# A change to a kernel

A Trainium2 kernel in raw Bass. Each change is traced through the code before it is run; then its result is given, and at the end why.

## The inputs

From the reference program:

~~~python
D_MODEL = 1024
BATCH = 1
SEQ = 256
DEPTH = 2
N_MIXERS = 2
N_HGRN_LAYERS = (DEPTH + 1) // 2
N_DSA_LAYERS = DEPTH // 2
HGRN_EXPAND = 128
HGRN_HEADS = D_MODEL // HGRN_EXPAND
HGRN_DK = HGRN_EXPAND
HGRN_DV = D_MODEL // HGRN_HEADS
HGRN_CHUNK = 32
ATT_HEADS = 16
ATT_HEAD_DIM = D_MODEL // ATT_HEADS
ATT_KV_HEADS = 2
ATT_GROUP = ATT_HEADS // ATT_KV_HEADS
IDX_HEADS = 8
IDX_HEAD_DIM = 64
TOPK_MAX = 256
Q_BLOCK = 128
DSA_SPLITS = (ATT_HEADS * ATT_HEAD_DIM, ATT_KV_HEADS * ATT_HEAD_DIM, ATT_KV_HEADS * ATT_HEAD_DIM,
              IDX_HEADS * IDX_HEAD_DIM, IDX_HEAD_DIM, IDX_HEADS)
DSA_IN_WIDTH = sum(DSA_SPLITS)
REL_BUCKETS = 32
REL_MAX_DIST = 128
D_FF = 2816
CONV_WIDTH = 3
EPS = 1e-6
NEG_BIG = -1e30
TINY = 1e-30
N_EVEN = (DEPTH + 1) // 2
N_ODD = DEPTH // 2
N_NORMS = 6
D_FF_2 = ((8 * D_MODEL // 3 + 127) // 128) * 128
FFN_RES = 0.5
SB_HEADS = 8
SB_HEAD_DIM = 64
SB_WIDTH = SB_HEADS * SB_HEAD_DIM
SB_BLOCK = 128
CONV_CH = D_MODEL // 2
def setup_inputs(seed=0):
    out = dict(first_inputs(seed))
    for name, value in second_inputs(seed + 1).items():
        if name != "x":
            out[name + "_2"] = value
    return out
def setup_inputs(seed=0):
    import zlib
    import numpy as np
    out = dict(_drawn_inputs(seed))
    spreads = {}
    factors = {'gla_b_gate_2': 8.0}
    for name, (base, spread) in spreads.items():
        noise = np.random.default_rng([zlib.crc32(name.encode()), seed]).standard_normal(out[name].shape)
        drawn = base * np.exp(spread * noise) if base else spread * noise
        out[name] = __import__('jax').numpy.asarray(drawn.astype(out[name].dtype))
    for name, factor in factors.items():
        out[name] = (out[name] * factor).astype(out[name].dtype)
    return out
~~~

## The kernel

This version passes the check below. Parts that the changes do not touch are left out, as marked.

~~~python
from contextlib import ExitStack
import math
import numpy as np
import concourse.bass as bass
from concourse import mybir
F32 = mybir.dt.float32
F32R = mybir.dt.float32r
BF16 = mybir.dt.bfloat16
U8 = mybir.dt.uint8
ALU = mybir.AluOpType
ACT = mybir.ActivationFunctionType
AX_X = mybir.AxisListType.X
P = 128
D = 1024
SEQ = 256
NTB = SEQ // P
NK = D // P
# ... lines 18 to 20 left out
RING = 4
# ... lines 22 to 26 left out
HG_HEADS = 8
GLA_HEADS = 4
ATT_HEADS = 16
IDX_HEADS = 8
# ... lines 31 to 40 stand in the diff
LEVELS = [1, 2, 4, 8, 16, 32, 64]
DISTS = 3 * P
BIAS_ROWS = 16
WARM_HEADS = 3
# ... lines 45 to 50 left out
HGRN_OUT, DSA_OUT, HYB_OUT, GLA_OUT = (2, 3, 0, 1), (0, 1, 2, 3), (0, 1, 2, 3), (1, 2, 3, 0)
FFN_SLOTS = [(2, 3, 0, 1), (0, 1, 2, 3), (2, 3, 0, 1), (0, 1, 2, 3), (2, 3, 0, 1), (1, 2, 3, 0)]
AT_BANKS = [0, 1, 6]
IDENT, CAUSAL, STRICT, TRI, ONES, ONEHOT, ZEROS = 0, 128, 256, 384, 512, 640, 1024
CONST_COLS = ZEROS + 512
def shape_constants():
    c = np.zeros((P, ZEROS), np.float32)
    i = np.arange(P)
    row, col = i[:, None], i[None, :]
    c[:, IDENT:IDENT + P] = np.eye(P)
    c[:, CAUSAL:CAUSAL + P] = np.where(col > row, NEG_BIG, 0.0)
    c[:, STRICT:STRICT + P] = np.where(row >= col, NEG_BIG, 0.0)
    c[:, TRI:TRI + P] = np.where(row >= col, -1.0, 0.0)
# ... lines 64 to 72 left out
    for n, m in enumerate(LEVELS):
        same = row // (2 * m) == col // (2 * m)
        masks[:, n] = same & (row // m % 2 == 0) & (col // m % 2 == 1)
    return c, masks
def group_of(groups, k):
    return next(n for n, g in enumerate(groups) if k in range(NK)[g])
# ... lines 79 to 81 left out
    def __call__(self, sem, more=1):
        self.n[sem] = self.n.get(sem, 0) + more
        return self.n[sem]
class Uses:
# ... lines 86 to 93 left out
    def skip(self, slot, n):
        self.uses[slot] += n
        self.dmas[slot] += 16 * n
def build(nc, A, out):
    with ExitStack() as ctx:
        def sb(name, shape, dt=F32):
            return ctx.enter_context(nc.sbuf_tensor(name, shape, dt))
        def sem(name):
            return ctx.enter_context(nc.semaphore(name))
# ... lines 103 to 116 left out
        ps = ctx.enter_context(nc.psum_tensor("ps", [P, 8, 512], F32))
        bias_dram = nc.dram_tensor("bias_rows", (ATT_HEADS, BIAS_ROWS, DISTS), F32, kind="Internal").ap()
        ident = const[:, IDENT:IDENT + P]
# ... lines 120 to 137 left out
        def words(a, n):
            return arena[:, a:a + n]
# ... lines 140 to 149 left out
        for name, src in [
# ... lines 151 to 157 left out
            ("conv_dw_w_2", A["conv_dw_w_2"].rearrange("l k (c p) -> (l k c) p", p=P)),
# ... lines 159 to 178 left out
        def col(name, i=0):
            c = row_of[name] + i
            return cols[:, c:c + 1]
# ... lines 182 to 216 left out
        gate_log, gate_decay = sem("gate_log"), sem("gate_decay")
        ix_dots, ix_relu, ix_acc = sem("ix_dots"), sem("ix_relu"), sem("ix_acc")
        keys_zeroed = sem("keys_zeroed")
        at_mask, at_bias, at_qk, at_max, at_exp, at_tr, at_pt, at_pv = (
# ... lines 221 to 226 stand in the diff
        block = ctx.enter_context(nc.Block())
        def col_slab(w, c0, n=SLAB):
            return w[:, bass.ds(c0, n)].rearrange("(c p) n -> p c n", p=P)
# ... lines 230 to 266 left out
        def hyb_views():
            return dict(
                q=words(0, 1024).rearrange("p (c t) -> p c t", t=SEQ), k_all=words(1024, 1024),
                k=words(1024, 1024).rearrange("p (c t) -> p c t", t=SEQ),
                gate=words(3072, 1024).rearrange("p (s c t) -> p s c t", s=2, t=SEQ),
# ... lines 272 to 278 stand in the diff
            v = t.rearrange("p (n two m) -> p n two m", two=2, m=m)
            return v[:, :, 0, :], v[:, :, 1, :]
        def turned_chunks(tb, g, base=4):
            a = tb * 2 + g.start % 2
            return ps[:, base + g.start // 2, :].rearrange("p (c t) -> p c t", t=P)[:, a:a + g.stop - g.start, :]
# ... lines 284 to 289 left out
        def _(sp):
            ring = Uses()
            def load(slot, pieces):
                u, _ = ring.take(slot, len(pieces))
                sp.wait_ge(slab_ready[slot], u + 1)
                for dst, src in pieces:
                    sp.dma_start(dst, src).then_inc(raw_full[slot], 16)
            def load_four_columns(w, c0, n):
                with sp.Fori(0, n) as i:
                    for s in range(RING):
                        sp.wait_ge(slab_ready[s], i + (ring.uses[s] + 1))
                        sp.dma_start(raw_cols(s), col_slab(w, i * (RING * SLAB) + (c0 + s * SLAB))).then_inc(raw_full[s], 16)
                for s in range(RING):
                    ring.skip(s, n)
# ... lines 304 to 306 left out
            def fetch_bias(piece):
                p0 = piece * BIAS_ROWS
                skewed = bass.AP(bias_dram.tensor, P - 1 - p0, [[DISTS - 1, BIAS_ROWS], [BIAS_ROWS * DISTS, ATT_HEADS], [1, SEQ]])
                sp.dma_start(bias_x[p0:p0 + BIAS_ROWS, :, :], skewed).then_inc(bias_in, 16)
            def load_ffn_and_bias(f):
# ... lines 312 to 318 left out
                for i in range(2, NF):
# ... lines 320 to 322 left out
                    if i == 2:
                        sp.wait_ge(bias_out, 16)
                        sp.wait_ge(h_ready, 2)
# ... lines 326 to 328 left out
            def load_ffn(f):
# ... lines 330 to 336 left out
                with sp.Fori(0, NF - 2) as i:
                    sp.wait_ge(slab_ready[c], i + (ring.uses[c] + 1))
                    sp.dma_start(raw_cols(c), col_slab(up, i * SLAB + 2 * SLAB)).then_inc(raw_full[c], 16)
                    sp.wait_ge(slab_ready[d], i + (ring.uses[d] + 1))
                    sp.dma_start(raw_cols(d), col_slab(up, i * SLAB + (FF + 2 * SLAB))).then_inc(raw_full[d], 16)
                    sp.wait_ge(slab_ready[a], i + (ring.uses[a] + 1))
                    sp.dma_start(raw_rows(a), row_slab(down, i * SLAB + SLAB)).then_inc(raw_full[a], 16)
                for s in (a, c, d):
                    ring.skip(s, NF - 2)
                load(b, [(raw_rows(b), row_slab(down, (NF - 1) * SLAB))])
            for tb in range(NTB):
                sp.dma_start(h[:, tb, :], A["x"][0, tb * P:tb * P + P, :]).then_inc(x_in[tb], 16)
            for s in range(RING):
                load(s, [(raw_cols(s), col_slab(hgrn_in, D + s * SLAB))])
            for p0, t, k, src in row_src[1:]:
                sp.dma_start(rows[p0:p0 + k, t, :], src).then_inc(rows_in, 16)
            sp.dma_start(const[:, CAUSAL:ZEROS], A["shape_const"][:, CAUSAL:ZEROS]).then_inc(tables_in, 16)
            sp.dma_start(masks_in, A["level_masks"]).then_inc(tables_in, 16)
            sp.dma_start(rel_bias_sb[0:BUCKETS, :], A["rel_bias"]).then_inc(tables_in, 16)
# ... lines 356 to 368 left out
            load(0, [(raw_cols(0, 64 * j, 64), k) for j, k in enumerate([k0, k0, k1, k1])])
# ... lines 370 to 374 left out
            load_out(hyb_out, HYB_OUT, HYB_OUT)
# ... lines 376 to 380 left out
            for j, col0 in enumerate(GLA_REST):
# ... lines 382 to 384 left out
            for tb in range(NTB):
                sp.wait_ge(h_ready, 2 * 11 - 1 + tb)
                sp.dma_start(out[0, tb * P:tb * P + P, :], h[:, tb, :]).then_inc(stored, 16)
            sp.wait_ge(stored, 16 * NTB)
        @block.gpsimd
        def _(pool):
            ring = Uses()
# ... lines 392 to 395 left out
            def low_one(slot):
                u, _ = ring.take(slot)
                low(slot, u)
            def low_four(n):
                with pool.Fori(0, n) as i:
                    for s in range(RING):
                        low(s, i + ring.uses[s])
                for s in range(RING):
                    ring.skip(s, n)
            def ffn_elsewhere(f):
                a, b, c, d = FFN_SLOTS[f]
                ring.skip(a, NF)
                ring.skip(b, 2)
                ring.skip(c, NF - 1)
                ring.skip(d, NF - 1)
# ... lines 411 to 413 left out
            ring.skip(1, 1)
# ... lines 415 to 417 left out
            for s in range(RING):
                ring.skip(s, 1)
# ... lines 420 to 422 left out
            ring.skip(3, 1)
            ffn_elsewhere(0)
            ring.skip(0, 1)
            ring.skip(1, 1)
            low_one(2)
            low_one(3)
            for s, n in enumerate((2, 1, 1, 1)):
                ring.skip(s, n)
            pool.wait_ge(bias_in, 16 * (P // BIAS_ROWS))
            dsa = dsa_views()
            for tb in range(NTB):
# ... lines 434 to 438 left out
                for g in range(0, ATT_HEADS, 4):
                    S = (tb + 1) * P
# ... lines 441 to 443 left out
            for s in (1, 2, 3, 0):
                low_one(s)
            ffn_elsewhere(1)
            ffn_elsewhere(2)
# ... lines 448 to 454 stand in the diff
            ring, want = Uses(), Tally()
            made = [0] * RING
            def link(ins):
                ins.then_inc(act_step, 1)
                act.wait_ge(act_step, want(act_step))
            def high(slot, u, full):
                act.wait_ge(raw_full[slot], full)
                act.wait_ge(slab_used[slot], u + 1)
                act.activation(w_hi[slot][:, :], raw[slot][:, :], ACT.Copy).then_inc(hi_done[slot], 1)
            def high_one(slot, dmas=1):
                high(slot, *ring.take(slot, dmas))
            def high_four(n):
                with act.Fori(0, n) as i:
                    for s in range(RING):
                        high(s, i + ring.uses[s], i * 16 + (ring.dmas[s] + 16))
                for s in range(RING):
                    ring.skip(s, n)
# ... lines 472 to 474 left out
            def evacuate(s, dst, scale=1.0, func=ACT.Copy, bank=None):
                act.wait_ge(slab_used[s], ring.uses[s] + 1)
                ins = act.activation(dst, ps[:, 4 + s if bank is None else bank, :], func, scale=scale).then_inc(proj_free[s], 1)
# ... lines 478 to 481 left out
            def square_half(tb, part, src, scale):
                at = 2 * tb + part
                act.activation(squares[:, part * 512:part * 512 + 512], src, ACT.Square, scale=scale, accum_out=ssq[:, at:at + 1])\
# ... lines 485 to 503 left out
            def square_product(tb, last, half):
                scale = (2.0 if half else 1.0) * D ** -0.5
                act.wait_ge(y_half, want(y_half))
                square_half(tb, 0, ps[:, 2 * tb, :], scale)
                if tb == 0:
                    act.wait_ge(half_done, want(half_done))
                else:
                    act.wait_ge(slab_used[last], ring.uses[last] + 1)
                square_half(tb, 1, ps[:, 2 * tb + 1, :], scale)
                root_of_sum(tb)
            def split_block(tb, groups, gains, base=4):
                before = want(turned, NK // 2) - NK // 2
                for g, gain in zip(groups, gains):
                    act.wait_ge(turned, before + (g.stop + 1) // 2)
                    act.activation(block_chunks(x_hi, tb, g), turned_chunks(tb, g, base), ACT.Copy, scale=gain).then_inc(x_hi_done, 1)
            def split_normed(tb, name, i):
                split_block(tb, EACH, [col(name, i * NK + c) for c in range(NK)])
            def split_first(tb):
                split_block(tb, EACH, [col("attn_norm", c) for c in range(NK)], 4 - 4 * tb)
            def ffn(conv, f_conv, f):
# ... lines 524 to 526 left out
                act.activation(ff_tok[:, 0, :], ps[:, 0, :], ACT.Copy).then_inc(tok_copied, 1)
                high_one(d)
                act.wait_ge(slab_used[b_], ring.uses[b_] + 1)
                act.activation(ff_tok[:, 1, :], ps[:, 2, :], ACT.Copy).then_inc(tok_copied, 1)
                a0, c0, d0 = ring.uses[a], ring.uses[c_] - 1, ring.uses[d] - 1
                ma, mc, md = ring.dmas[a], ring.dmas[c_] - 16, ring.dmas[d] - 16
# ... lines 533 to 539 left out
                def start_gate(b, i, odd):
# ... lines 541 to 543 left out
                    if conv:
                        for g in range(2):
                            c = i * 2 + (row_of["ffn_conv_w"] + f_conv * 132 + 88 + g * 22 + b)
                            cb = i * 2 + (row_of["ffn_conv_b"] + f_conv * 44 + g * 22 + b)
                            ins = act.activation(ff_c[:, b, g, :], bank[:, g * SEQ:g * SEQ + SEQ], ACT.Identity,
                                                 bias=cols[:, bass.ds(cb, 1)], scale=cols[:, bass.ds(c, 1)])
# ... lines 550 to 555 left out
                def first_taps(g, i):
                    for b in range(2):
# ... lines 558 to 560 left out
                        act.activation(ff_c[:, b, g, :], ff_u[:, b, g, :], ACT.Identity, bias=cols[:, bass.ds(cb, 1)],
                                       scale=cols[:, bass.ds(c, 1)]).then_inc(first_tap[g][b], 1)
# ... lines 563 to 575 left out
                def split(b, i, last):
# ... lines 577 to 583 left out
                    act.activation(dst[:, b, :], ff_g[:, b, :], ACT.Copy).then_inc(gt_hi[b], 1)
# ... lines 585 to 633 left out
            act.dma_start(ident, A["shape_const"][:, IDENT:IDENT + P]).then_inc(first_in, 16)
# ... lines 635 to 640 left out
            def columns(a, z, times):
                act.wait_ge(rows_turned, times)
                act.activation(cols[:, a:z], ps[:, 0:2, :].rearrange("p b n -> p (b n)")[:, a:z], ACT.Copy).then_inc(cols_ready, 1)
# ... lines 644 to 670 left out
            for s in range(RING):
                high_one(s)
                act.wait_ge(slab_used[s], ring.uses[s])
# ... lines 674 to 690 left out
            def normed_ffn(f, norm, updates, conv=False, f_conv=0, after_out=True, last=None, half=False, gain=None, first=True):
                a, b_, c_, _ = FFN_SLOTS[f]
# ... lines 693 to 729 left out
            high_one(0, 4)
# ... lines 731 to 738 left out
            act.wait_ge(slab_used[0], ring.uses[0] + 1)
            for j in range(2):
                half = slice(64 * j, 64 * j + 64)
                ins = act.activation(dsa["k"][half, :, j, :], ps[half, 4, :].rearrange("p (g t) -> p g t", t=SEQ), ACT.Copy,
                                     scale=-64 ** -0.5)
# ... lines 744 to 746 left out
            def exps(n):
                S = (n // ATT_HEADS + 1) * P
                act.wait_ge(at_max, n + 1)
                logit = dsa["a"][:, n // 2 % 3, n % 2, 0:S]
                act.activation(logit, logit, ACT.Exp, scale=-1.0,
                               bias=dsa["att_min"][:, n:n + 1], accum_out=dsa["att_sum"][:, n:n + 1]).then_inc(at_exp, 1)
            SPLITS = range(16, 28, 3)
            for n in range(UNITS):
                exps(n)
                if n in SPLITS:
                    high_one((1 + SPLITS.index(n)) % RING)
# ... lines 758 to 769 left out
            high_one(FFN_SLOTS[2][2])
# ... lines 771 to 773 left out
            for l in range(2):
# ... lines 775 to 779 left out
                if l == 0:
                    high_one(2)
                square_h(1, updates)
                split_normed(1, "norm_g_2", l * 6 + 2)
                if l == 1:
                    high_one(2)
                high_one(3)
                fetch_gain(A["norm_g_2"][l, 3])
                if l == 0:
                    hyb = hyb_views()
                    def sigmoid_gate(s, half):
                        evacuate(s, hyb["gate"][:, half, :, :].rearrange("p c t -> p (c t)"), func=ACT.Sigmoid, bank=5)
                    def softplus_logs(pair, pairs=1):
                        heads = range(2 * pair, 2 * (pair + pairs))
                        for hd in heads:
                            act.wait_ge(sb_min, hd + 1)
                            logs = hyb["l"][:, hd % 4, :]
                            link(act.activation(logs, logs, ACT.Exp))
                        for hd in heads:
                            logs = hyb["l"][:, hd % 4, :]
                            act.activation(logs, logs, ACT.Ln, bias=1.0).then_inc(sb_ln, 1)
                    def stick_weights(pair):
                        for hd in (2 * pair, 2 * pair + 1):
# ... lines 803 to 805 left out
                            act.activation(hyb["w"][:, hd % 4, :], ps[:, hd % 4, 0:3 * P], ACT.Exp).then_inc(sb_w, 1)
                    made[2] += 1
                    high_one(2)
                    sigmoid_gate(3, 0)
                    high_one(3)
                    for s in range(2):
                        evacuate(s, hyb["v"][:, s, :], bank=s)
                        high_one(s)
                    evacuate(2, words(0, 512), bank=6)
                    high_one(2)
                    evacuate(3, words(1024, 512), 64 ** -0.5, bank=7)
                    high_one(3)
                    softplus_logs(0)
                    softplus_logs(1)
                    made[0] += 1
                    sigmoid_gate(1, 1)
# ... lines 822 to 827 stand in the diff
                    evacuate(3, words(1536, 512), 64 ** -0.5, bank=7)
# ... lines 829 to 840 stand in the diff
                    preload(ACT.Silu, 155)
                    def conv_high(c):
                        act.wait_ge(cv_silu, c + 1)
                        act.activation(x_hi[:, 4 + c, :], hyb["cs"][:, c, :], ACT.Copy).then_inc(x_hi_done, 1)
                    for c in range(4):
                        act.wait_ge(cv_back, c // 2 + 1)
                        act.activation(hyb["cs"][:, c, :], ps[:, 6 + c // 2, c % 2 * SEQ:c % 2 * SEQ + SEQ], ACT.Silu,
                                       bias=col("conv_ln_b_2", c), scale=col("conv_ln_g_2", c)).then_inc(cv_silu, 1)
# ... lines 849 to 851 left out
                    high_one(FFN_SLOTS[3][0])
                    high_one(FFN_SLOTS[3][1])
                    preload(ACT.Sqrt)
                else:
                    la = gla_views()
                    act.dma_start(w_gate[0:GATE_RANK, :], A["gla_w_gate_2"][0]).then_inc(gate_in, 16)
                    for s in range(2):
                        evacuate(s, la["v"][:, s, :], bank=s)
                        high_one(s)
                    for s in (3, 0, 1, 2):
                        made[s] += 1
                    high_one(2)
                    for c in range(4):
                        act.wait_ge(gate_mm, 1)
                        ins = act.activation(la["x"][:, c * SEQ:c * SEQ + SEQ], ps[:, 2 + c // 2, c % 2 * SEQ:c % 2 * SEQ + SEQ],
                                             ACT.Identity, bias=col("gla_b_gate_2", c))
# ... lines 868 to 870 left out
                    link(act.activation(la["e"], la["e"], ACT.Exp, scale=-1.0))
                    act.activation(la["e"], la["e"], ACT.Ln, bias=1.0).then_inc(gate_ln, 1)
                    high_one(3)
                    act.wait_ge(gate_log, 1)
                    act.activation(la["f"], la["x"], ACT.Exp, scale=1.0 / GLA_TAU).then_inc(gate_decay, 1)
                    for s in range(RING - 1):
                        high_one(s)
                    linear_attention(GLA_HEADS, [(3, 2), (0, 3)], [(1, 0), (2, 1), (3, 2), (0, 3)], EACH,
                                     [col("gla_norm_g_2", c % 2) for c in range(NK)])
                out_last = (HYB_OUT, GLA_OUT)[l][RING - 1]
# ... lines 881 to 890 left out
        def _(dve):
            used, made, want, lows = [0] * RING, [0] * RING, Tally(), Uses()
# ... lines 893 to 900 left out
            def copy_product(s, at, parts=(P, 512), scale=1.0, bank=None):
# ... lines 902 to 905 left out
                dve.tensor_scalar(dst, src, scale, None, ALU.mult).then_inc(proj_free[s], 1)
# ... lines 907 to 925 left out
            def split_block(tb, groups, gains, base=4):
                for g, gain in zip(groups, gains):
                    if g.start % 2 == 0:
                        dve.wait_ge(x_hi_done, want(x_hi_done, 2 // (g.stop - g.start)))
                    dve.scalar_tensor_tensor(block_chunks(x_lo, tb, g), turned_chunks(tb, g, base), gain,
                                             block_chunks(x_hi, tb, g).bitcast(F32), ALU.mult, ALU.subtract).then_inc(x_ready, 1)
            def split_normed(tb, name, i):
                split_block(tb, EACH, [col(name, i * NK + c) for c in range(NK)])
# ... lines 934 to 979 left out
            def low_one(slot):
                u, _ = lows.take(slot)
                dve.wait_ge(hi_done[slot], u + 1)
                dve.tensor_tensor(w_lo[slot][:, :], raw[slot][:, :], w_hi[slot][:, :].bitcast(F32), ALU.subtract)\
                    .then_inc(slab_ready[slot], 1)
            def low_part(slot, part):
                at = slice(part * 1024, part * 1024 + 1024)
                if part == 0:
                    u, _ = lows.take(slot)
# ... lines 989 to 995 left out
            def residual_ffn(f, norm, out_slots, normed=False, first=True):
                a, b_, _, _ = FFN_SLOTS[f]
# ... lines 998 to 1160 left out
            def linear_attention(la, H, dv, groups, gains, value_lows, elsewhere, low_after):
# ... lines 1162 to 1164 left out
                base = want(la_factors, 0)
# ... lines 1166 to 1183 left out
                def next_level(n, g):
                    m = LEVELS[n]
                    dve.wait_ge(la_factors, base + 2 * n + g + 1)
# ... lines 1187 to 1210 left out
                for n in range(H // 2):
                    dve.wait_ge(la_scores, want(la_scores))
                    dve.tensor_tensor(by_head(scores, n), by_head(flat(n), 0),
                                      ident.unsqueeze(1).broadcast_to([P, 4, P]), ALU.mult).then_inc(la_masked, 1)
# ... lines 1215 to 1326 left out
            for tb in range(NTB):
                S = (tb + 1) * P
# ... lines 1329 to 1341 left out
            for tb in range(NTB):
                S = (tb + 1) * P
                score = dsa["score"][:, tb, 0:S]
                diag = dsa["score"][:, tb, S - P:S]
                link(dve.tensor_tensor(diag, diag, const[:, CAUSAL:CAUSAL + P], ALU.add))
                rest, src = dsa["rest"][:, 0:S], score
                for _ in range(TOP_K // 8):
# ... lines 1349 to 1353 left out
                diag = dsa["mask"][:, tb, S - P:S]
                dve.tensor_tensor(diag, diag, const[:, CAUSAL:CAUSAL + P], ALU.subtract).then_inc(at_mask, 1)
            UNITS = NTB * ATT_HEADS
            def logits(n):
                tb, hd = divmod(n, ATT_HEADS)
                S = (tb + 1) * P
# ... lines 1360 to 1368 left out
            def copy_turned(pair):
                S = (pair // (ATT_HEADS // 2) + 1) * P
# ... lines 1371 to 1409 left out
            for l in range(2):
                ffn(False, 0, 2 + 2 * l)
                after_ffn(2 + 2 * l, ("norm_g_2", l * 6 + 2), True, 2 if l == 0 else None)
                if l == 0:
                    hyb = hyb_views()
                    pad = CONV_TAPS - 1
                    dve.memset(hyb["pad"][:, :, 0:pad], 0.0)
                    lows.skip(2, 1)
                    def gated_half(half, u_slot, gate_slot):
# ... lines 1419 to 1421 left out
                        dve.wait_ge(slab_used[u_slot], used[u_slot] + 1)
                        dve.wait_ge(proj_free[gate_slot], made[gate_slot] + 1)
                        dve.tensor_tensor(hyb["pad"][:, 2 * half:2 * half + 2, pad:pad + SEQ],
                                          ps[:, 4, :].rearrange("p (c t) -> p c t", t=SEQ), hyb["gate"][:, half, :, :], ALU.mult)\
# ... lines 1426 to 1432 stand in the diff
                                return
                            k, c = taps.pop(0)
                            src, dst, w = hyb["pad"][:, c, k:k + SEQ], hyb["co"][:, c, :], col("conv_dw_w_2", k * 4 + c)
                            before = last_tap.get(c)
                            last_tap[c] = want(cv_tap)
                            if k == 0:
                                dve.tensor_scalar(dst, src, w, col("conv_dw_b_2", c), ALU.mult, ALU.add).then_inc(cv_tap, 1)
                            else:
                                dve.wait_ge(cv_tap, before)
                                dve.scalar_tensor_tensor(dst, src, w, dst, ALU.mult, ALU.add).then_inc(cv_tap, 1)
                    def stick_bound(hd):
# ... lines 1444 to 1446 left out
                        dve.tensor_scalar(hyb["l"][:, hd % 4, :], ps[:, hd % 4, 0:3 * P], SOFTPLUS_EDGE, None, ALU.min)\
                            .then_inc(sb_min, 1)
                    def stick_softplus(hd):
# ... lines 1450 to 1452 left out
                        dve.tensor_tensor(hyb["sp"][:, hd % 4, :], ps[:, hd % 4, 0:3 * P], hyb["l"][:, hd % 4, :], ALU.max)\
# ... lines 1454 to 1462 left out
                    convolve(3)
                    low_one(3)
                    convolve(2)
                    low_one(0)
                    low_one(1)
                    convolve(9)
                    low_one(2)
                    convolve(7)
                    bounds(0)
                    low_one(3)
                    convolve(6)
                    softplus(0)
                    convolve(5)
                    bounds(1)
                    convolve(12)
                    softplus(1)
                    for s in (0, 1):
                        used[s] += 1
                        made[s] += 1
                    convolve(CONV_TAPS * 2 - (3 + 2 + 9 + 7 + 6 + 5 + 12))
# ... lines 1483 to 1503 stand in the diff
                    link(ins)
                    for tb in range(NTB):
                        ins = dve.bn_aggr(ln_mv[:, 2 * tb:2 * tb + 2], ln_stats[:, 6 * tb:6 * tb + 6])
                        if tb == NTB - 1:
                            ins.then_inc(cv_ms, 1)
                    dve.wait_ge(cv_std, 1)
                    link(dve.reciprocal(ln_rstd, ln_std))
# ... lines 1511 to 1516 stand in the diff
                            .then_inc(x_ready, 1)
                    low_one(FFN_SLOTS[3][0])
                    low_one(FFN_SLOTS[3][1])
                else:
# ... lines 1521 to 1531 left out
                    copy_product(3, 0, scale=P ** -0.5)
                    copy_product(0, 512, scale=P ** -0.5)
# ... lines 1534 to 1545 left out
                    linear_attention(la, GLA_HEADS, SLAB, EACH, [col("gla_norm_g_2", c % 2) for c in range(NK)], [], [0] * RING,
# ... lines 1547 to 1549 left out
                residual_ffn(3 + 2 * l, ("norm_g_2", l * 6 + 4), (HYB_OUT, GLA_OUT)[l], True, l == 1)
# ... lines 1551 to 1559 left out
        def _(pe):
            used, made, want = [0] * RING, [0] * RING, Tally()
            def three(out_ap, a, b, start, stop):
                (a_hi, a_lo), (b_hi, b_lo) = a, b
                pe.matmul(out_ap, a_hi, b_hi, start=start, stop=False, skip_group_check=True)
                pe.matmul(out_ap, a_hi, b_lo, start=False, stop=False, skip_group_check=True)
                return pe.matmul(out_ap, a_lo, b_hi, start=False, stop=stop, skip_group_check=True)
# ... lines 1567 to 1621 left out
            def keep_warm(n, bank=7):
                z = zeros.bitcast(BF16)
                for _ in range(n):
                    pe.matmul(ps[:, bank, :], z[:, 0:P], z[:, 0:512], start=True, stop=True, skip_group_check=True)
# ... lines 1626 to 1633 left out
            def project_out(slots, need, at={}, ks=range(NK)):
                for tb in range(NTB):
                    for k in ks:
                        s, kk = slots[k // 2], k % 2
                        if (tb, k) in at:
                            at[tb, k]()
                        if tb == 0 and kk == 0:
                            pe.wait_ge(slab_ready[s], used[s] + 2)
                        pe.wait_ge(x_ready, need(tb, k))
                        for half in range(2):
                            ins = three(ps[:, 2 * tb + half, :], acts(k, tb * P, P), weights(s, kk * D + half * 512, 512),
                                        k == 0, k == NK - 1)
                            if k == NK - 1 and half == 0:
                                ins.then_inc(y_half, 1)
                        if tb == 0 and k == NK - 1:
                            ins.then_inc(half_done, 1)
                        if tb == NTB - 1 and kk == 1:
                            ins.then_inc(slab_used[s], 1)
                for s in slots[ks.start // 2:ks.stop // 2]:
                    used[s] += 1
# ... lines 1654 to 1656 left out
            def project_out_turned(slots, groups, warm):
                base = [x_new(len(groups)), x_new(len(groups)), x_new(0)]
# ... lines 1659 to 1662 left out
            def ffn(f, late=False, before_end=lambda: None):
# ... lines 1664 to 1693 left out
                def two_sums(s, bank, a):
                    for k in range(NK):
# ... lines 1696 to 1698 left out
                        ins = pe.matmul(ps[:, bank, 0:SEQ], w_lo[s][:, at:at + P], x_hi[:, k, :], start=False, stop=k == NK - 1,
                                        skip_group_check=True)
# ... lines 1701 to 1773 left out
            def linear_attention(la, H, dv, rest, first):
# ... lines 1775 to 1801 left out
                def outputs(tb, within):
                    for hd in range(H):
# ... lines 1804 to 1806 left out
                        if within:
                            ins = pe.matmul(o, la["scores"][:, n * P:n * P + P], v_of(la, tb, hd, dv),
                                            start=c % 512 == 0, stop=tb == 0,
                                            skip_group_check=True)
                        else:
                            ins = pe.matmul(o, la["cross"][:, hd * P:hd * P + P], v_of(la, 0, hd, dv), start=False, stop=True,
                                            skip_group_check=True)
# ... lines 1814 to 1866 left out
            def index_dots(pair):
                tb = min(pair, 1)
                S = (tb + 1) * P
# ... lines 1870 to 1894 left out
            def queries_keys(pair):
                tb, c = divmod(pair, PAIRS_IN_BLOCK)
                S = (tb + 1) * P
                if pair >= 3:
                    pe.wait_ge(at_max, 2 * (pair - 2))
                pe.matmul(ps[:, AT_BANKS[pair % 3], 0:2 * S].rearrange("p (j s) -> p j s", j=2), dsa["q"][:, c, tb * P:tb * P + P],
                          dsa["k"][:, c // (PAIRS_IN_BLOCK // 2), :, 0:S], start=True, stop=True, skip_group_check=True)\
                    .then_inc(at_qk, 1)
            def turn_probs(pair):
# ... lines 1904 to 1906 left out
                for j in range(2):
                    pe.wait_ge(at_exp, 2 * pair + j + 1)
                    for sb_ in range(tb + 1):
                        at = (j * (tb + 1) + sb_) * P
                        ins = pe.transpose(ps[:, 2 + pair % 2, at:at + P], dsa["a"][:, pair % 3, j, sb_ * P:sb_ * P + P], ident)
                ins.then_inc(at_tr, 1)
            def values(pair):
# ... lines 1914 to 1918 left out
                for j in range(2):
                    hd = 2 * c + j
                    o = ps[:, 4 + hd // 8, hd % 8 * 64:hd % 8 * 64 + 64]
                    for sb_ in range(tb + 1):
                        at = (j * (tb + 1) + sb_) * P
                        ins = pe.matmul(o, dsa["pt"][:, pair % 2, at:at + P], dsa["v"][:, sb_, kv:kv + 64],
                                        start=sb_ == 0, stop=sb_ == tb, skip_group_check=True)
                ins.then_inc(at_pv, 1)
            turned_blocks = want(xn_ready, 0)
            keep_warm(8)
# ... lines 1929 to 1936 left out
            keep_warm(6)
# ... lines 1938 to 1942 left out
            for l in range(2):
                turn_block(0)
                if l == 0:
                    hyb = hyb_views()
# ... lines 1947 to 1960 left out
                    def stick_logits(hd):
                        a, c = hd % 2 * 64, hd // 2
                        q, k = hyb["q"][a:a + 64, c, :], hyb["k"][a:a + 64, c, :]
# ... lines 1964 to 1966 left out
                        pe.matmul(bank[:, 0:SEQ], k[:, 0:P], q, start=True, stop=False, skip_group_check=True)
                        pe.matmul(bank[:, SEQ:SEQ + P], k[:, P:SEQ], q[:, P:SEQ], start=False, stop=False, skip_group_check=True)
                        for c0 in (0, SEQ):
                            ins = pe.matmul(bank[:, c0:c0 + P], ident, const[:, STRICT:STRICT + P], start=False, stop=False,
                                            skip_group_check=True)
                        ins.then_inc(sb_z, 1)
                    def stick_rest(hd):
                        pe.wait_ge(sb_sp, hd + 1)
                        bank, sp_ = ps[:, hd % 4, :], hyb["sp"][:, hd % 4, :]
                        tri, minus = const[:, TRI:TRI + P], const[:, ONES:ONES + P]
                        pe.matmul(bank[:, 0:SEQ], tri, sp_[:, 0:SEQ], start=False, stop=False, skip_group_check=True)
                        pe.matmul(bank[:, P:SEQ], minus, sp_[:, SEQ:3 * P], start=False, stop=False, skip_group_check=True)
                        pe.matmul(bank[:, SEQ:3 * P], tri, sp_[:, SEQ:3 * P], start=False, stop=True, skip_group_check=True)\
                            .then_inc(sb_rest, 1)
                    def stick_values(hd):
                        pe.wait_ge(sb_w, hd + 1)
                        a, c = hd % 2 * 64, hd // 2
                        w = hyb["w"][:, hd % 4, :]
                        o = ps[a:a + 64, 4 + c // 2, c % 2 * SEQ:c % 2 * SEQ + SEQ]
                        v0, v1 = v_of(hyb, 0, hd, 64), v_of(hyb, 1, hd, 64)
                        pe.matmul(o[:, 0:P], v0, w[:, 0:P], start=True, stop=True, skip_group_check=True)
# ... lines 1988 to 1997 stand in the diff
                        step(2 * pair)
                        step(2 * pair + 1)
                    heads(stick_logits, 0)
                    slab_into(4, 0)
# ... lines 2002 to 2007 left out
                    heads(stick_values, 0)
                    heads(stick_rest, 1)
                    slab_into(7, 3)
                    all_copied()
# ... lines 2012 to 2028 stand in the diff
                            at = c % 2 * SEQ + tb * P
                            ins = pe.transpose(ps[:, 6 + c // 2, at:at + P], xn[:, tb, c * P:c * P + P], ident)
                        if c % 2 == 1:
                            ins.then_inc(cv_back, 1)
                    keep_warm(8, 4)
                    project_out(HYB_OUT, lambda tb, k: base + k - 1, ks=range(4, NK))
                    turn_after(0, base + 6)
                else:
# ... lines 2037 to 2048 left out
                    for c in range(4):
                        ins = pe.matmul(ps[:, 2 + c // 2, c % 2 * SEQ:c % 2 * SEQ + SEQ], w_gate[0:GATE_RANK, c * P:c * P + P],
                                        la["rank"], start=True, stop=True, skip_group_check=True)
# ... lines 2052 to 2061 left out
_INS = ["x", "attn_norm", "ffn_norm", "hgrn_w_in", "hgrn_w_out", "hgrn_gate_norm", "hgrn_lower_bounds", "dsa_w_in",
        "dsa_w_out", "rel_bias", "ffn_w_up", "ffn_conv_w", "ffn_conv_b", "ffn_w_down", "final_norm", "norm_g_2",
        "ffn1_w_in_2", "ffn1_w_out_2", "ffn2_w_in_2", "ffn2_w_out_2", "hyb_w_in_2", "hyb_w_out_2", "conv_dw_w_2",
# ... lines 2065 to 2080 left out
~~~

## The check

Each version is built for the chip and then run in the instruction-level simulator with its race detector on. The run must end, and the outputs must be finite and agree with the reference within bounds. A version can fail by a data race, a semaphore race, a deadlock, NaN or inf, wrong values, a read of memory that it has not written, or a refusal by the build. The simulator fills memory that was never written with NaN and refuses most reads of bytes that still belong to an earlier tile. The race detector takes semaphore waits and drains, with what follows from them, as order. Queue order serves between TensorE's matmuls and transposes, except in the row-tile case below; on another engine it does not order a compute instruction's write after an earlier compute instruction's read, whatever the distance. It also counts as data races, when nothing orders them, two engines on one PSUM bank and 32-partition quadrant, reads included; two matmuls from different row tiles of one tiling mode into one bank and quadrant; and two Pool instructions in which different Q7 cores both read or both write the same 16 partitions, the cores being counted from each operand's start partition. A wait on an engine's compute instruction covers its earlier compute instructions. Most reads of SBUF or PSUM bytes last written under another tensor's name are refused, padding included.

## Change 1, to the kernel above

~~~diff
--- before.py
+++ after.py
@@ -31,10 +31,13 @@
 TOP_K = 64
 SB_HEADS = 8
 CONV_TAPS = 31
+PE_TAPS = 5
 GATE_RANK = 16
 GLA_TAU = 16.0
 SOFTPLUS_EDGE = 20.0
 CONV_CHUNKS = 4
+VECTOR_TAPS = CONV_CHUNKS * CONV_TAPS - 2 * PE_TAPS
+PE_TAP_LIST = [(k, c) for k in range(CONV_TAPS - PE_TAPS, CONV_TAPS) for c in (2, 3)]
 TAPS_AHEAD, TAPS_BETWEEN = 64, 8
 BUCKETS = 32
 MAX_DIST = 128
@@ -221,6 +224,7 @@
             sem("at_mask"), sem("at_bias"), sem("at_qk"), sem("at_max"), sem("at_exp"), sem("at_tr"), sem("at_pt"), sem("at_pv"))
         sb_z, sb_min, sb_ln, sb_sp, sb_rest, sb_w, sb_pv = (
             sem("sb_z"), sem("sb_min"), sem("sb_ln"), sem("sb_sp"), sem("sb_rest"), sem("sb_w"), sem("sb_pv"))
+        diag_done = sem("diag_done")
         cv_tap, cv_turn, cv_ms, cv_std, cv_norm, cv_back, cv_silu = (
             sem("cv_tap"), sem("cv_turn"), sem("cv_ms"), sem("cv_std"), sem("cv_norm"), sem("cv_back"), sem("cv_silu"))
         stored = sem("stored")
@@ -272,7 +276,8 @@
                 v=proj[:, 8:10, :], pad=words(5120, 4 * (SEQ + CONV_TAPS - 1)).rearrange("p (c t) -> p c t", c=4),
                 co=words(6400, 1024).rearrange("p (c t) -> p c t", t=SEQ), cs=words(7424, 1024).rearrange("p (c t) -> p c t", t=SEQ),
                 l=words(8448, 1536).rearrange("p (b n) -> p b n", b=4),
-                sp=words(9984, 1536).rearrange("p (b n) -> p b n", b=4), w=words(11520, 1536).rearrange("p (b n) -> p b n", b=4))
+                sp=words(9984, 1536).rearrange("p (b n) -> p b n", b=4), w=words(11520, 1536).rearrange("p (b n) -> p b n", b=4),
+                diag=words(13056, 2 * PE_TAPS * P).rearrange("p (j n) -> p j n", n=P))
         def sums_before(f):
             return f * (NF - 2) - min(f, 2)
         def halves(t, m):
@@ -448,7 +453,9 @@
             for s, n in ((0, 3), (1, 3), (2, 1), (3, 4)):
                 ring.skip(s, n)
             low_one(2)
-            ring.skip(2, 2)
+            ring.skip(2, 1)
+            pool.wait_ge(cv_tap, VECTOR_TAPS)
+            low_one(2)
             ffn_elsewhere(3)
         @block.scalar
         def _(act):
@@ -822,6 +829,9 @@
                     stick_weights(0)
                     high_one(0)
                     high_one(1)
+                    for j, (k, c) in enumerate(PE_TAP_LIST):
+                        act.activation(hyb["diag"][:, j, :], ident, ACT.Copy, scale=col("conv_dw_w_2", k * 4 + c))\
+                            .then_inc(diag_done, 1)
                     evacuate(2, words(512, 512), bank=6)
                     stick_weights(1)
                     high_one(2)
@@ -829,12 +839,12 @@
                     softplus_logs(2, 2)
                     stick_weights(2)
                     stick_weights(3)
-                    high_one(3)
                     act.wait_ge(sb_pv, SB_HEADS)
                     for b in range(2):
                         act.activation(x_hi[:, 2 * b:2 * b + 2, :], ps[:, 4 + b, :].rearrange("p (c t) -> p c t", t=SEQ), ACT.Copy)\
                             .then_inc(x_hi_done, 1)
                     preload(ACT.Sqrt)
+                    high_one(3)
                     act.wait_ge(cv_ms, 1)
                     act.activation(ln_std, ln_mv.rearrange("p (b s) -> p b s", s=2)[:, :, 1], ACT.Sqrt, bias=eps_col)\
                         .then_inc(cv_std, 1)
@@ -1426,7 +1436,7 @@
                             .then_inc(proj_free[u_slot], 1)
                         dve.wait_ge(proj_free[u_slot], made[u_slot] + 1)
                     last_tap = {}
-                    taps = [(k, 2 * half + c) for half in range(2) for k in range(CONV_TAPS) for c in range(2)]
+                    taps = [(k, 2 * half + c) for half in range(2) for k in range(CONV_TAPS - half * PE_TAPS) for c in range(2)]
                     def convolve(n):
                         for _ in range(n):
                             if not taps:
@@ -1483,21 +1493,19 @@
                     gated_half(1, 0, 1)
                     low_one(0)
                     low_one(1)
-                    convolve(16)
-                    low_one(2)
+                    convolve(14)
+                    lows.skip(2, 1)
                     bounds(2)
                     bounds(3)
-                    convolve(11)
+                    convolve(10)
                     softplus(2)
                     softplus(3)
                     convolve(16)
                     low_of_banks(2)
                     convolve(CONV_CHUNKS * CONV_TAPS)
-                    low_one(3)
                     for s in (2, 3):
                         used[s] += 2
                         made[s] += 2
-                    dve.wait_ge(cv_tap, CONV_CHUNKS * CONV_TAPS)
                     dve.wait_ge(cv_turn, 1)
                     for tb in range(NTB):
                         ins = dve.bn_stats(ln_stats[:, 6 * tb:6 * tb + 6], ps[:, 6 + tb, :])
@@ -1511,6 +1519,7 @@
                     for tb in range(NTB):
                         dve.tensor_scalar(xn[:, tb, 0:512], ps[:, 6 + tb, :], ln_mv[:, 2 * tb:2 * tb + 1], ln_rstd[:, tb:tb + 1],
                                           ALU.subtract, ALU.mult).then_inc(cv_norm, 1)
+                    low_one(3)
                     for c in range(4):
                         dve.wait_ge(x_hi_done, want(x_hi_done))
                         dve.tensor_tensor(x_lo[:, 4 + c, :], hyb["cs"][:, c, :], x_hi[:, 4 + c, :].bitcast(F32), ALU.subtract)\
@@ -1988,10 +1997,21 @@
                         pe.matmul(o[:, P:SEQ], v0, w[:, P:SEQ], start=True, stop=False, skip_group_check=True)
                         pe.matmul(o[:, P:SEQ], v1, w[:, SEQ:3 * P], start=False, stop=True, skip_group_check=True)\
                             .then_inc(sb_pv, 1)
+                    diagonals = list(enumerate(PE_TAP_LIST))
+                    def conv_taps(n):
+                        for _ in range(n):
+                            j, (k, c) = diagonals.pop(0)
+                            pe.wait_ge(diag_done, j + 1)
+                            for tb in range(NTB):
+                                pe.matmul(ps[:, 6 + tb, c * P:c * P + P], hyb["pad"][:, c, k + tb * P:k + tb * P + P],
+                                          hyb["diag"][:, j, :], start=j == 0, stop=False, skip_group_check=True)
                     def conv_turned():
-                        pe.wait_ge(cv_tap, CONV_CHUNKS * CONV_TAPS)
+                        pe.wait_ge(cv_tap, VECTOR_TAPS)
                         for tb in range(NTB):
-                            for c in range(4):
+                            for c in (2, 3):
+                                pe.matmul(ps[:, 6 + tb, c * P:c * P + P], hyb["co"][:, c, tb * P:tb * P + P], ident,
+                                          start=False, stop=True, skip_group_check=True)
+                            for c in range(2):
                                 ins = pe.transpose(ps[:, 6 + tb, c * P:c * P + P], hyb["co"][:, c, tb * P:tb * P + P], ident)
                         ins.then_inc(cv_turn, 1)
                     def heads(step, pair):
@@ -2012,17 +2032,18 @@
                     heads(stick_logits, 2)
                     heads(stick_logits, 3)
                     heads(stick_values, 1)
-                    keep_warm(18)
+                    conv_taps(6)
+                    keep_warm(6, 0)
                     heads(stick_rest, 2)
                     heads(stick_rest, 3)
-                    keep_warm(4)
+                    conv_taps(2)
                     heads(stick_values, 2)
                     heads(stick_values, 3)
-                    keep_warm(8)
+                    conv_taps(2)
+                    keep_warm(4, 0)
                     base = x_new(6)
-                    project_out(HYB_OUT, lambda tb, k: base + k // 2 + 1, ks=range(4))
-                    conv_turned()
-                    keep_warm(16, 4)
+                    project_out(HYB_OUT, lambda tb, k: base + k // 2 + 1, {(1, 0): conv_turned}, range(4))
+                    keep_warm(8, 4)
                     pe.wait_ge(cv_norm, NTB)
                     for c in range(4):
                         for tb in range(NTB):
~~~

### Trace

1. The hunks in order.
   - Constants: `PE_TAPS = 5`, so `VECTOR_TAPS = 4*31 - 10 = 114`; `PE_TAP_LIST` holds 10 pairs, k = 26..30 with c in (2, 3).
   - A new semaphore, `diag_done`.
   - `hyb_views`: new `diag`, arena words 13056 to 13056 + 1280 = 14336.
   - Pool: one `ring.skip(2, ...)` becomes a wait on `cv_tap` 114 and `low_one(2)`.
   - ScalarE: ten diagonal writes after `high_one(1)`; `high_one(3)` moves after `preload(ACT.Sqrt)`.
   - VectorE: half 1 of `taps` shortened; `convolve` counts 16/11 become 14/10; `low_one(2)` becomes a skip; `low_one(3)` moves later; the wait on `cv_tap` 124 goes.
   - TensorE: new `conv_taps` into banks 6 and 7; `conv_turned` accumulates c = 2, 3 and transposes c = 0, 1.
   - TensorE order: `keep_warm(18)` becomes `conv_taps(6)` plus `keep_warm(6, 0)`; later ones become `conv_taps(2)`, `conv_taps(2)`, `keep_warm(4, 0)`; `conv_turned` runs inside `project_out` at (1, 0).

2. Tap counts. Half 0 gives 31*2 = 62 taps and half 1 gives 26*2 = 52, in all 114, which is `VECTOR_TAPS`. The first phase is 3+2+9+7+6+5+12 = 44, then 62 - 44 = 18, so half 0 is finished before `gated_half(1, 0, 1)`. After that 14 + 10 + 16 = 40 are taken and the final `convolve(124)` pops the last 12 and returns on `if not taps`. `cv_tap` therefore ends at 114, so the waits of Pool and TensorE can be met.

3. Does the removed `dve.wait_ge(cv_tap, 124)` leave a gap? VectorE next waits `cv_turn` 1, and TensorE raises it only after `pe.wait_ge(cv_tap, VECTOR_TAPS)`. The order is still there.

4. The diagonal matmul. `hyb["pad"][:, c, k + tb*P : +P]` is stationary, [channel, t]; `diag[:, j, :]` is [channel, channel]. The output is [t, channel] = pad * w. The slice ends at most at 30 + 128 + 128 = 286 = SEQ + 30, inside `pad`. Both operands are F32 in SBUF. `ident` scaled per partition by `col("conv_dw_w_2", k*4 + c)` is the right weight row. The bias is still added by VectorE at k = 0.

5. Written bits in banks 6 and 7. j = 0 is (26, 2), `start=True`: it clears the bank and writes columns 256..383. j = 1 is (26, 3), columns 384..511, bits clear, so it overwrites. j = 2..9 add. `conv_turned` adds `co` for c = 2, 3 with `start=False`, and only then transposes c = 0, 1 into columns 0..255 of the same bank. The Trainium skill's PSUM page states that a clear takes the bits and not the data, so the finished sums survive the transposes.

6. Does `conv_taps` read `pad` and `diag` in time? `diag_done` >= j + 1 orders each diagonal. Half 1 of `pad` is written by `gated_half(1, 0, 1)`, raising `proj_free[0]`; `all_copied()` is printed before, but its body and those of `slab_into` are left out. The old code issued `keep_warm(18)` into bank 7 here, which fits bank 7 having been emptied; bank 6 is evacuated by ScalarE earlier than bank 7. What exactly `all_copied` waits for cannot be read.

7. Where do the new `keep_warm(6, 0)` calls write? `keep_warm` does `pe.matmul(ps[:, bank, :], z[:, 0:P], z[:, 0:512], start=True, stop=True, ...)` with zeros: all 512 columns of bank 0 become zero, on all partitions. It contains no wait in its printed body.

8. What is in bank 0 at that moment? The order on TensorE is `heads(stick_logits, 2)`, `heads(stick_logits, 3)`, `heads(stick_values, 1)`, `conv_taps(6)`, `keep_warm(6, 0)`, `heads(stick_rest, 2)`. Pair 2 is heads 4 and 5; `bank` in `stick_rest` is `ps[:, hd % 4, :]`, so head 4 is in bank 0. The line binding `bank` inside `stick_logits` is left out, but VectorE's readers, `ps[:, hd % 4, 0:3 * P]` in `stick_bound` and `stick_softplus`, name the same bank. `stick_rest(4)` accumulates with `start=False` onto those logits. Bank 0 is thus live.

9. Is any order put between VectorE's reads of bank 0 for head 4 and the zero writes? VectorE reads it in `bounds(2)` and `softplus(2)`, which come after 14 and a further 10 taps. TensorE learns of `softplus` through `pe.wait_ge(sb_sp, hd + 1)` = 5, but that wait sits in `stick_rest(4)`, behind the warm matmuls. Between head 4's logits and them, the printed waits are only `sb_w` 3 and 4 in `stick_values`, and `diag_done` up to 6.

10. Could those waits carry the order through ScalarE? `sb_w` 3 and 4 come from `stick_weights(1)`, and the diagonals are issued earlier still. ScalarE depends on head 4 first in `softplus_logs(2, 2)`, at `act.wait_ge(sb_min, 5)`, which follows `stick_weights(1)` and `high_one(2)` on its queue. Lines 803 to 805 of `stick_weights` are left out, but pair 1 needs only `sb_rest` of heads 2 and 3 in its data. No printed path reaches TensorE from the read by VectorE of head 4's logits.

11. So TensorE writes bank 0 while VectorE may read it, in the same quadrants. The PSUM page says hardware neither arbitrates nor stalls a two-engine access to one bank and quadrant, and asks for a semaphore guard by bank. Even without an overlap, head 4's logits are zeroed before `stick_rest(4)` adds to them, so its weights would come out wrong but finite.

12. The second call, `keep_warm(4, 0)`, follows `heads(stick_values, 3)`, which waited `sb_w` up to 8; ScalarE's exponential of bank 0 for head 4 is then done, and VectorE's reads precede it through `sb_sp`. That one is ordered, and `project_out` overwrites bank 0 next.

13. Remaining places. `high_one(3)` and `low_one(3)` are both moved before the second `project_out`, which needs slot 3 with ks 4..7; the first uses slots 0 and 1 only. Pool's `low_one(2)` replaces VectorE's, and `lows.skip(2, 1)` keeps the count. `conv_turned` at (1, 0) waits on `cv_tap`, which depends on nothing issued after it, so no cycle shows. The arena's length is left out, so the fit of word 14336 cannot be confirmed.

14. Weighing: the zeroing of bank 0 by `keep_warm(6, 0)` is certain from the issue order, and its write is unordered with the VectorE reads of head 4. Wrong values would also follow, but the race detector should report the unordered PSUM access before any output is compared. The forecast is a data race on bank 0.

Verdict before the run: it fails with a data race (chance of passing: 4 in 100).

### Result

The version failed with a data race.

~~~text
PsumBankConflict: PSUM bank conflict (core 0): PE WRITE(ps) and the earlier DVE READ(ps) both use PSUM bank 0, partitions 0-31, and nothing orders them: the earlier instruction is DVE instruction #1072 and engine PE is only synchronized with DVE instructions through #1055.
Prior Instruction I-4094 : DVE TensorScalarPtr wait:S[sb_sp]>=1 out=[dt.float32@arena_set+8448:[[16384, 128], [1, 384]]] in=[dt.float32@ps_set:[[4096, 128], [1, 384]], 20] op0=AluOpType.min reverse0=False op1=AluOpType.bypass reverse1=False apply_transpose=False is_tensor_scalar_addr=False is_scalar_tensor_tensor=False is_tensor_tensor_scan=False negate_second_output=False  update:S[sb_min]++1
Current Instruction I-9578 :  PE Matmult out=[dt.float32@ps_set:[[4096, 128], [1, 512]]] in=[dt.bfloat16@const_set+2048:[[3072, 128], [1, 512]], dt.bfloat16@const_set+2048:[[3072, 128], [1, 128]]] start_tensor_calc=True stop_tensor_calc=True tile_size=(128, 128) tile_position=(0, 0) 
~~~

## Trying a fix

Steps 8 to 11 found it: the Matmult I-9578 is `keep_warm(6, 0)`, and DVE #1072, raising `sb_min`, is `stick_bound`; PE is ordered only through #1055. Banks 0 to 7 all hold live data after `conv_taps(6)`, so warming must precede it, in bank 7.

~~~diff
--- before.py
+++ after.py
@@ -2033,6 +2033,6 @@
                     heads(stick_logits, 3)
                     heads(stick_values, 1)
+                    keep_warm(6)
                     conv_taps(6)
-                    keep_warm(6, 0)
                     heads(stick_rest, 2)
                     heads(stick_rest, 3)
~~~

Bank 0 keeps head 4's logits, and bank 7 is warmed where the passing kernel ran `keep_warm(18)`. The first tap's `start=True` then clears bank 7's bits, so the zeros are overwritten. `keep_warm(4, 0)` stays, since it follows the `sb_w` 8 wait. The remaining risks are faults hidden so far: earlier users of the arena words under `diag`, and the transposes beside the sums in banks 6 and 7. The slab counts balance, so passing is more likely. Chance of passing: 77 in 100.

The patched version passed the check.

The run confirms that the fault is gone, and the check finds no other behind it; the patched version was not run on a chip. This is a cure: all six warming matmuls and ten taps stay; only the place of the six in the queue and their bank, 7 instead of 0, change. "Banks 0 to 7 all hold live data" and "must precede it" are false: `stick_values` writes bank 4 for heads 0 to 3 and bank 5 only from head 4, so bank 5 was another candidate, untested.

## Why change 1 failed

The PSUM page of the Trainium skill decides the case: two engines on one bank and quadrant need a semaphore guard. Before the change `keep_warm(18)` wrote its default bank 7, which held no logits; the `sb_sp` waits in `stick_rest` covered bank 0. `keep_warm(4, 0)` stays ordered by the `sb_w` waits up to 8.

A chip would be harmed (not run): the page says such an overlap raises `PSUM_COLLISION`, and by the code the logits are zeroed before `stick_rest(4)` in any case.

The trace in hindsight. The forecast before the run was right, and steps 7 to 10 decided it. Step 9 offered the reads of `bounds(2)` and `softplus(2)`; the message names the first. Step 6 rested on the left-out `all_copied` and `slab_into`; the patched version writes banks 6 and 7 at the same place, so the check accepts that order. Step 13 left the arena's length open; the same `diag` words build in the patched version. Step 8 inferred the bank of `stick_logits` from its readers. The second consequence, the zeroed logits of step 11, is absent from the patched version, since its zeros go to bank 7 before the first tap.

To carry over. When warm-up matmuls are redirected to another PSUM bank, list what that bank holds at that point in TensorE's queue, and check that nothing still needs those contents and that a wait already passed there follows every other engine's earlier access to it.
